# A change to a kernel

A Trainium2 kernel in raw Bass for eight cores. Each change is traced through the code before it is run; then its result is given, and at the end why.

## The inputs

From the reference program:

~~~python
D_MODEL = 1024
BATCH = 1
SEQ = 512
DEPTH = 1
HEAD_DIM = 128
GDN_HEADS = 4
GDN_QK = GDN_HEADS * HEAD_DIM
GDN_V = GDN_HEADS * HEAD_DIM
GDN_CONV = 4
GDN_CHUNK = 64
NSA_HEADS = 4
NSA_KV_GROUPS = 1
NSA_HPG = NSA_HEADS // NSA_KV_GROUPS
NSA_Q = NSA_HEADS * HEAD_DIM
NSA_KV = NSA_KV_GROUPS * HEAD_DIM
CMP_LEN = 32
CMP_STRIDE = 16
SLC_BLOCK = 64
SLC_TOPK = 16
WINDOW = 512
NSA_Q_BLOCK = 64
FORCE_SCORE = 1.0e4
MEM_LEN = 256
XA_HEADS = 4
XA_HEAD_DIM = D_MODEL // XA_HEADS
D_FF = ((8 * D_MODEL // 3 + 255) // 256) * 256
ROPE_THETA = 10000.0
LN_EPS = 1e-5
RMS_EPS = 1e-6
NEG = -1.0e30
ATTN_SCALE = HEAD_DIM ** -0.5
DN_ALPHA = (2 * DEPTH) ** 0.25
DN_BETA = (8 * DEPTH) ** -0.25
IN_SPLITS = (3 * GDN_QK, GDN_V, GDN_HEADS, GDN_HEADS, NSA_Q, 6 * NSA_KV, 3 * NSA_HEADS, D_MODEL, D_MODEL)
N_IN = sum(IN_SPLITS)
kernel_name = "hybrid_gdn_nsa_deepnorm_block"
~~~

The reference program's inputs, by name, type and shape, before any split over the cores:

~~~text
x: float32 [1, 512, 1024]
mem: float32 [1, 256, 1024]
positions: int32 [1, 512]
w_in: float32 [1, 1024, 5396]
gdn_conv_w: float32 [1, 4, 1536]
gdn_a_log: float32 [1, 4]
gdn_dt_bias: float32 [1, 4]
gdn_norm_w: float32 [1, 128]
cmp_pos_k: float32 [1, 32, 128]
cmp_pos_v: float32 [1, 32, 128]
cmp_k_w1: float32 [1, 4096, 128]
cmp_k_w2: float32 [1, 128, 128]
cmp_v_w1: float32 [1, 4096, 128]
cmp_v_w2: float32 [1, 128, 128]
w_up_gdn: float32 [1, 512, 1024]
w_up_nsa: float32 [1, 512, 1024]
w_mix_out: float32 [1, 1024, 1024]
ln1_g: float32 [1, 1024]
ln1_b: float32 [1, 1024]
xa_wq: float32 [1, 1024, 1024]
xa_wk: float32 [1, 1024, 1024]
xa_wv: float32 [1, 1024, 1024]
xa_wo: float32 [1, 1024, 1024]
ln2_g: float32 [1, 1024]
ln2_b: float32 [1, 1024]
ffn_w_gate: float32 [1, 1024, 2816]
ffn_w_up: float32 [1, 1024, 2816]
ffn_w_down: float32 [1, 2816, 1024]
ln3_g: float32 [1, 1024]
ln3_b: float32 [1, 1024]
~~~

## The kernel

This version passes the check below. Parts that the changes do not touch are left out, as marked.

~~~python
from contextlib import ExitStack
import numpy as np
import concourse.bass as bass
from concourse import mybir
F32 = mybir.dt.float32
BF16 = mybir.dt.bfloat16
F32R = mybir.dt.float32r
I32 = mybir.dt.int32
ALU = mybir.AluOpType
ACT = mybir.ActivationFunctionType
AX_X = mybir.AxisListType.X
NCORES = 8
P = 128
S, D, ML = 512, 1024, 256
T = S // NCORES
OWN = S - T
KD = D // P
R = S // P
H = 4
HD = 128
XH = 4
XD = D // XH
FF = 2816
FH = FF // 2
JF = FH // P
FB, FA = (512, 512, 384), (0, 512, 1024)
# ... lines 27 to 32 stand in the diff
GDN_CONV = 4
CMP_LEN, CMP_STRIDE = 32, 16
N_CMP = S // CMP_STRIDE - CMP_LEN // CMP_STRIDE + 1
ALPHA = 2.0 ** 0.25
COL_QG, COL_K, COL_V, COL_Z = 0, H * HD, 2 * H * HD, 3 * H * HD
COL_A = 4 * H * HD
COL_QN = COL_A + 2 * H
COL_KV6 = COL_QN + H * HD
COL_GN = COL_KV6 + 6 * HD
COL_GA = COL_GN + 3 * H
COL_GB = COL_GA + D
C_IDENT, C_UPPER, C_ONES, C_PAIR, C_LEVEL = 0, P, 2 * P, 3 * P, 4 * P
# ... lines 45 to 54 left out
C_END = C_ROWS + 8
# ... lines 56 to 69 left out
STREAM += [(name, i) for name, loads in (("upb", 2), ("upa", 2), ("mix", 4), ("xq", 4), ("xk", 4),
                                         ("xv", 4), ("xo", 4), ("ff", 3 * KD), ("down", JF)) for i in range(loads)]
PLACE = {load: n for n, load in enumerate(STREAM)}
N_RING_STREAM = PLACE["ff", 0]
NRING = 6
FRESH = {("cmp", 1): 6, ("mix", 2): 8, ("mix", 3): 7, ("xq", 1): 9, ("xq", 2): 10, ("xq", 3): 11, ("xk", 0): 12, ("xk", 1): 13,
         ("xk", 2): 14, ("xk", 3): 15, ("xv", 0): 16, ("xv", 1): 17, ("xv", 2): 18, ("xv", 3): 19, ("ff", 11): 20}
HELD = {("ff", 12): ("upa", 0)}
NSLOT = NRING + len(FRESH)
def slots_in_order():
    slot, before, oldest = [], [], 0
    for n, load in enumerate(STREAM):
# ... lines 82 to 84 left out
        elif load in HELD:
# ... lines 86 to 93 left out
    return slot, before, [slot[:n].count(slot[n]) + 1 for n in range(len(STREAM))]
SLOT, BEFORE, TURN = slots_in_order()
class Chain:
    def __init__(self, eng, sem):
        self.eng, self.sem, self.n = eng, sem, 0
    def do(self, ins):
        self.n += 1
        ins.then_inc(self.sem, 1)
    def wait(self):
        self.eng.wait_ge(self.sem, self.n)
# ... lines 104 to 110 stand in the diff
            return ctx.enter_context(nc.semaphore(name))
        KB = 1024
        base = 16512
        def reg(name, shape, at_kb, dt=F32):
            n = 4 * int(np.prod(shape[1:]))
            assert base + int(at_kb * KB) + n <= nc.sbuf_usable_end, (name, at_kb)
            return nc.alloc_sbuf_tensor_at(name, shape, dt, offset=base + int(at_kb * KB))
        cst = reg("cst", [P, C_END], 0)
        vecT = cst[:, C_VEC:C_VEC + 113]
        small = reg("small", [P, 352], 7.75)
# ... lines 121 to 123 left out
        RT, AT = 17.25, 65.25
# ... lines 125 to 132 left out
        GT = BT + 28
# ... lines 134 to 200 left out
        xn = reg("xn", [P, 512], AT + 36)
# ... lines 202 to 205 left out
        mT = reg("mT", [P, KD, ML], GT)
# ... lines 207 to 216 left out
        mN = slots[SLOT[PLACE["upa", 0]]].rearrange("p (m d) -> p m d", m=2)
        def sm(a, n):
            return small[:, a:a + n]
        dtb, alog, abg = cst[:, C_DTB:C_DTB + 4], cst[:, C_ALOG:C_ALOG + 4], sm(8, 80)
# ... lines 221 to 230 left out
        def const(c, n=P):
            return cst[:, c:c + n]
        ident, upper, ones, pair = const(C_IDENT), const(C_UPPER), const(C_ONES), const(C_PAIR)
# ... lines 234 to 236 left out
        banks = ctx.enter_context(nc.psum_tensor("banks", [P, 8, 512], F32))
        pb = [banks[:, n, :] for n in range(8)]
        x_loaded = [sem(f"x{n}_loaded") for n in range(5)]
        first_loaded, second_loaded = sem("first_loaded"), sem("second_loaded")
        slot_loaded = [sem(f"slot{n}_loaded") for n in range(NSLOT)]
        ring_used = sem("ring_used")
        cst_loaded, xown_loaded, mem_loaded, ln_rows, ln_gain, out_stored = (sem(k) for k in (
            "cst_loaded", "xown_loaded", "mem_loaded", "ln_rows", "ln_gain", "out_stored"))
        zeroed = sem("zeroed")
        g_spread, sums_made, sums_hi, sums_lo, pick_done = (sem(k) for k in (
            "g_spread", "sums_made", "sums_hi", "sums_lo", "pick_done"))
        own_cut = sem("own_cut")
        x_hi, x_lo, w_hi, w_lo, win_ps, win_out = (sem(k) for k in ("x_hi", "x_lo", "w_hi", "w_lo", "win_ps", "win_out"))
        act_chain, dve_chain = sem("act_chain"), sem("dve_chain")
        abg_loaded, abg_t, abg_tcopied, abg_ps, abg_copied = (
            sem(k) for k in ("abg_loaded", "abg_t", "abg_tcopied", "abg_ps", "abg_copied"))
        rope_arg, rope_act, rope_done = sem("rope_arg"), sem("rope_act"), sem("rope_done")
        pads_zero, conv_done, kv_silu = sem("pads_zero"), sem("conv_done"), sem("kv_silu")
        sq_done, sq_ps, ss_done = (sem(k) for k in ("sq_done", "sq_ps", "ss_done"))
        scal_dve, scal_act, g_ready, gc_ps, gc_done = (sem(k) for k in ("scal_dve", "scal_act", "g_ready", "gc_ps", "gc_done"))
        k_ps, v_tps, kn_done, vn_done = (sem(k) for k in ("k_ps", "v_tps", "kn_done", "vn_done"))
        own_out, own_turn_ps, own_turned, qn_roped = (sem(k) for k in ("own_out", "own_turn_ps", "own_turned", "qn_roped"))
        qrn_done, q_l2, qdec_done = (sem(k) for k in ("qrn_done", "q_l2", "qdec_done"))
        win_roped, blk_done, hc4_done, h_ps, h_done, kc_done, vs_ps, vs_done = (sem(k) for k in (
            "win_roped", "blk_done", "hc4_done", "h_ps", "h_done", "kc_done", "vs_ps", "vs_done"))
        gcb_ps, dmin_done, expq_done, dexp_done, dmask_done, kq_ps, attn_done, kk_ps, a2_done = (sem(k) for k in (
            "gcb_ps", "dmin_done", "expq_done", "dexp_done", "dmask_done", "kq_ps", "attn_done", "kk_ps", "a2_done"))
        a2_odd, x_odd = sem("a2_odd"), sem("x_odd")
        x_zero, diag_cut, blk_inv = sem("x_zero"), sem("diag_cut"), sem("blk_inv")
        diag_back = sem("diag_back")
        z_ps, zi_done, x_ps, xi_done, y_ps, yi_done, wt_ps, wt_done = (sem(k) for k in (
            "z_ps", "zi_done", "x_ps", "xi_done", "y_ps", "yi_done", "wt_ps", "wt_done"))
        v_ps, v_done, st_ps, st_done, o_ps, osq_done, orn_done, oa_done = (sem(k) for k in (
            "v_ps", "v_done", "st_ps", "st_done", "o_ps", "osq_done", "orn_done", "oa_done"))
# ... lines 271 to 283 stand in the diff
        def head(h, n=P):
            return slice(h * n, (h + 1) * n)
        def chunk(c):
            return slice(c * P, (c + 1) * P)
        def part(p):
            return slice(256 * p, 256 * p + 256)
        def odd(t, l):
            return t.rearrange("p (q two b) -> p q two b", two=2, b=1 << l)[:, :, 1, :]
        def even(t, l):
            return t.rearrange("p (q two b) -> p q two b", two=2, b=1 << l)[:, :, 0, :]
# ... lines 294 to 320 left out
        def _(sp):
            def load(n):
                name, i = STREAM[n]
                if BEFORE[n] is not None:
                    old, old_i = STREAM[BEFORE[n]]
                    if old == "win":
                        sp.wait_ge(w_lo, split_after(2 * old_i + 1))
                    else:
                        sp.wait_ge(ring_used, used(old, old_i))
                if name == "ff":
                    src = ffn_main[i // 3 * 2 + i % 3] if i % 3 < 2 else ffn_rest[i // 3]
                else:
                    src = ffn_down[i] if name == "down" else stream[n]
                sp.dma_start(slots[SLOT[n]][:, 0:src.shape[-1]], src).then_inc(slot_loaded[SLOT[n]], 16)
            def loads(first, end):
                for n in range(PLACE[first], PLACE[end]):
                    load(n)
            def x_part(n):
                sp.dma_start(xraw[:, X_PARTS[n]:X_PARTS[n + 1], :], xT[:, X_PARTS[n]:X_PARTS[n + 1], :]).then_inc(x_loaded[n], 16)
            def w_part(p, done):
                cols = slice(2 * P * W_PARTS[p], 2 * P * W_PARTS[p + 1])
                sp.dma_start(slots[0][:, cols], stream[0][:, cols]).then_inc(done, 16)
# ... lines 343 to 350 left out
            sp.dma_start(abg_w[:, :, :], w_abg).then_inc(abg_loaded, 16)
            load(1)
            sp.dma_start(posi[:, :], pos[0].partition_broadcast(P)).then_inc(cst_loaded, 16)
            sp.dma_start(w2s[:, :, :], w2).then_inc(cst_loaded, 16)
            sp.dma_start(cst[:, :], table).then_inc(cst_loaded, 16)
            load(2)
            loads(("q", 0), ("cmp", 1))
            sp.wait_ge(v_tps, H)
            loads(("cmp", 1), ("mix", 2))
            sp.wait_ge(win_ps, N_WIN - 1)
            load(PLACE["mix", 2])
            sp.wait_ge(kq_ps, 1)
            loads(("mix", 3), ("xq", 1))
            sp.wait_ge(z_ps, 2 * H)
            load(PLACE["xq", 1])
            sp.wait_ge(vs_ps, 2)
            load(PLACE["xq", 2])
            sp.wait_ge(qn_roped, 1)
            sp.wait_ge(kc_done, 3)
            load(PLACE["xq", 3])
            sp.wait_ge(z_ps, H * len(LEVELS))
            load(PLACE["xk", 0])
            sp.wait_ge(own_turned, 3)
            sp.wait_ge(wt_ps, H)
            load(PLACE["xk", 1])
            sp.wait_ge(st_ps, R - 1)
            load(PLACE["xk", 2])
            sp.wait_ge(v_ps, R)
            loads(("xk", 3), ("xv", 2))
# ... lines 380 to 389 stand in the diff
            loads(("ff", 12), ("down", 0))
            for j in range(JF):
                load(PLACE["down", j])
            for p in range(2):
                sp.wait_ge(ln_done, 4 + p + 1)
                sp.dma_start(out[:, part(p)], xn[:, part(p)]).then_inc(out_stored, 16)
            sp.wait_ge(out_stored, 32)
        @block.gpsimd
        def _(pool):
            for part_of_x in range(5):
# ... lines 400 to 421 left out
            pool.dma_start(mT[:, :, :], memT).then_inc(mem_loaded, 16)
            pool.wait_ge(z_ps, H * len(LEVELS))
            pool.dma_start(xown[:, :], x_own).then_inc(xown_loaded, 16)
        @block.tensor
        def _(pe):
            mm, turn = nc.tensor.matmul, nc.tensor.transpose
# ... lines 428 to 439 left out
            def window_step(n, k):
                (hi, lo), c, ps = w_buffers(n), chunk(k), tile_bank(n)
# ... lines 442 to 459 left out
            def half_load(bank, lhsT, name, i, first, last_load):
# ... lines 461 to 465 left out
                last.then_inc(ring_used, 1)
            def parted(name, w, lhsT, first, last):
                order = [(p, k) for p in range(2) for k in range(2)] if last else [(p, k) for k in range(2) for p in range(2)]
                for p, k in order:
                    for hf in range(2):
                        at = 1024 * k + 512 * hf + 256 * p
                        ins = mm(pb[PAIR[name][p]][head(hf, T), part(p)], lhsT(k), w[:, at:at + 256], start=first and k == 0,
                                 stop=last and k == 1)
                    if last and (p, k) == (0, 1):
                        ins.then_inc(half_done, 1)
                ins.then_inc(ring_used, 1)
            def wait_turned(n, p):
                pe.wait_ge(turn_done, 2 * (n - 1) + p + 1)
            def halves(bank, lhsT, name, loads):
                for i in range(loads):
                    half_load(bank, lhsT, name, i, 0, loads - 1)
            def parted_halves(lhsT, name, loads, turned=None, on_residual=False):
                for i in range(loads):
# ... lines 484 to 500 stand in the diff
                if name == "q":
                    w = ring_wait(name, i)
                    for k in range(4):
                        last = mm(pb[4][0:T + GDN_CONV - 1, :], xo[:, 4 * i + k, :], w[:, 512 * k:512 * k + 512],
                                  start=i == 0 and k == 0, stop=i == 1 and k == 3)
                    last.then_inc(ring_used, 1)
                else:
                    half_load({"zn": 5, "ga": 6, "gb": 7}[name], own, name, i, 0, 3)
            def turn_keys(h):
                pe.wait_ge(*((kv_silu, 1), (abg_copied, 3), (kn_done, 2), (kn_done, 4))[h])
# ... lines 511 to 513 left out
                for c in range(R):
                    last = turn(pb[2 + h % 2][:, chunk(c)], kvT[:, h, chunk(c)], ident)
                last.then_inc(k_ps, 1)
            def turn_values(h):
# ... lines 518 to 520 left out
                for c in range(R):
                    last = turn(pb[2 + h % 2][:, chunk(c)], kvT[:, H + h, chunk(c)], ident)
# ... lines 523 to 528 left out
            def keys_keys(h):
                pe.wait_ge(*((expq_done, 3), (expq_done, 4), (a2_done, 1), (a2_done, 2))[h])
                for c in range(R):
                    last = mm(pb[2 + h % 2][:, chunk(c)], kvT[:, h, chunk(c)], kvT[:, h, chunk(c)], start=True, stop=True)
                last.then_inc(kk_ps, 1)
            def own_turns():
                n = T + GDN_CONV - 1
                pe.wait_ge(own_out, 1)
                for h in range(H):
                    last = turn(pb[4][:, head(h)][:, 0:n], qraw[0:n, head(h)], ident[0:n, 0:n])
                last.then_inc(own_turn_ps, 1)
                pe.wait_ge(own_out, 2)
                for h in range(H):
                    last = turn(pb[5][:, head(h)], znraw[:, head(h)], ident)
                last.then_inc(own_turn_ps, 1)
            def compress(half):
                w = [ring_wait("cmp", 2 * half + n) for n in range(2)]
                for l in range(16):
                    for n in range(2):
                        g = 2 * n + l % 2
                        last = mm(pb[4][head(g, 32), 0:P], blk[:, n, 16 * half + l, :], w[n][:, chunk(l)],
                                  start=half == 0 and l < 2, stop=half == 1 and l >= 14)
                        if l == 15:
                            last.then_inc(ring_used, 1)
            pe.wait_ge(zeroed, 2)
            for _ in range(16):
# ... lines 555 to 565 left out
            for c in range(R):
                mm(pb[3][:, head(c, 20)], abgT[:, chunk(c)], groups, start=True, stop=True)
# ... lines 568 to 618 left out
            for h in range(H):
                last = mm(pb[2][:, head(h, T)], kvT[:, h, chunk(R - 1)], qn[:, h, :], start=True, stop=True)
# ... lines 621 to 627 left out
            def half_products(n, h):
                for c in range(R):
                    last = mm(pb[5][head(c % 2, T), head(2 * h + c // 2, T)], A2Todd[LEVELS[n]][:, h, c, :],
                              even(Xinv[:, h, chunk(c)], LEVELS[n]), start=True, stop=True)
                last.then_inc(z_ps, 1)
            def turn_odd(n, k, h):
                pe.wait_ge(x_odd, H * n + k + 1)
                for m in range(2):
                    last = turn(pb[h][:, chunk(m)], Xodd[:, h, 2 * m:2 * m + 2, :].rearrange("p c j -> p (c j)"), ident)
                last.then_inc(y_ps, 1)
            def merge(n, k, h):
                pe.wait_ge(yi_done, H * n + k + 1)
                pe.wait_ge(zi_done, H * n + k + 1)
                for m in range(2):
                    last = mm(pb[h][:, chunk(m)], Yodd[:, h, m, :], Zodd[:, h, m, :, :].rearrange("p g j -> p (g j)"),
                              start=True, stop=True)
                last.then_inc(x_ps, 1)
            def turn_branch_values(n):
                pe.wait_ge(own_out, 3 + n)
                for c in range(R):
                    last = turn(pb[6 + n][:, chunk(c)], nsaT[:, 2 + n, chunk(c)], ident)
# ... lines 649 to 683 left out
            for h in range(H):
                pe.wait_ge(xi_done, H + h + 1)
                for c in range(R):
                    last = turn(pb[h][:, chunk(c)], Xinv[:, h, chunk(c)], ident)
# ... lines 688 to 693 left out
            for h in range(H):
                pe.wait_ge(yi_done, 2 * H + h + 1)
                for c in range(R):
                    last = mm(pb[h][T:P, head(c, T)], A2T[:, h, c * P + T:(c + 1) * P], even(Xinv[:, h, chunk(c)], 6),
# ... lines 698 to 709 left out
            for h in range(H):
                pe.wait_ge(yi_done, 3 * H + h + 1)
                for c in range(1, R):
                    last = mm(pb[h][:, chunk(c)], kdec[:, h, chunk(c)], Yinv[:, h, chunk(c)], start=True, stop=True)
                last.then_inc(wt_ps, 1)
            def turn_probs(i):
                pe.wait_ge(s_p, i + 1)
                for k in range(R):
                    last = turn(pb[4 + i][:, chunk(k)], pn[:, i, chunk(k)], ident)
                last.then_inc(pt_ps, 1)
            def v_intra(c):
                if c >= 2:
                    pe.wait_ge(v_done, 2 * (c - 1))
                for h in range(H):
                    last = mm(pb[c % 2][:, head(h)], Yinv[:, h, chunk(c)], vnat[:, h, chunk(c)],
# ... lines 725 to 727 left out
            def branch(b, ks):
                pe.wait_ge(pt_done, 2 * b + 2)
                for k in ks:
                    last = mm(ob, vn[:, b, chunk(k)], pT[:, b, k, :], start=False, stop=(b, k) == (1, R - 1))
# ... lines 732 to 735 left out
            for c in range(R):
                if c:
                    for h in range(H):
                        if h % 2 == 0:
                            pe.wait_ge(st_done, 2 * (c - 1) + h // 2 + 1)
                        last = mm(pb[c % 2][:, head(h)], wTneg[:, h, chunk(c)], state[:, h, :], start=False,
                                  stop=h == H - 1)
                    last.then_inc(v_ps, 1)
                if c == 0:
                    pe.wait_ge(cs_p, 2)
                    for g in range(2):
                        last = turn(pb[3][0:32, chunk(g)], pc[:, g, :], ident)
# ... lines 748 to 753 left out
                if c < R - 1:
                    for h in range(H):
                        if h % 2 == 0:
                            pe.wait_ge(v_done, 2 * c + h // 2 + 1)
                        last = mm(pb[2][:, head(h)], ktail[:, h, chunk(c)], vnew[:, h, :], start=True, stop=True)
# ... lines 759 to 765 left out
                mm(pb[3][:, head(h, T)], state[:, h, :], q_dec[:, h, :], start=h == 0, stop=False)
            pe.wait_ge(v_done, 2 * R)
            for h in range(H):
                last = mm(pb[3][:, head(h, T)], vnew[:, h, :], attn[:, h, :], start=False, stop=h == H - 1)
            last.then_inc(o_ps, 1)
            branch(1, range(R)).then_inc(ob_ps, 1)
            pe.wait_ge(osq_done, 2)
            mm(pb[1][:, 0:H * T], ones, o_sq.rearrange("p h t -> p (h t)"), start=True, stop=True).then_inc(sq_ps, 1)
            open_sums("mix")
            pe.wait_ge(ob_done, 1)
# ... lines 776 to 781 stand in the diff
            def norm_rows(n, v):
                rows = slice(32 * (n - 1), 32 * (n - 1) + KD)
                for j in range(4):
                    for hf in range(2):
                        pick = ident[rows, rows][:, 4 * hf + j:4 * hf + j + 1].to_broadcast([KD, T])
                        last = mm(pb[NORM_BANKS[n - 1][v]][head(hf, T), chunk(j)], pick,
                                  cst[rows, C_NORMS + P * v:C_NORMS + P * (v + 1)], start=True, stop=True)
                last.then_inc(ln_rows, 1)
            def norm_turn(n, bank_pair):
                norm_rows(n, 0)
# ... lines 792 to 800 stand in the diff
            turn_halves((3, 7), xqH, halves_out, 1)
            def turn_qk(h):
                pe.wait_ge(qk_done, h + 1)
                for j in range(4):
                    last = turn(pb[h][:, chunk(j)], qkH[:, h, chunk(j)], ident)
                last.then_inc(qkt_ps, 1)
            def mem_scores(g):
                for k in range(KD):
                    last = mm(pb[4 + g][:, 0:ML], qkT[:, k, 2 * g:2 * g + 2, :].rearrange("p h t -> p (h t)"), mT[:, k, :],
                              start=k == 0, stop=k == KD - 1)
                last.then_inc(s_ps, 1)
            def turn_px(g):
                pe.wait_ge(s_p, 4 + g + 1)
                for m in range(2):
                    last = turn(pb[7][:, chunk(m)], px[:, g, chunk(m)], ident)
                last.then_inc(pt_ps, 1)
            def mix_memory(g, ks):
                pe.wait_ge(pt_done, 4 + g + 1)
                for k in ks:
                    for m in range(2):
                        at = (k % 2) * ML + g * P
                        last = mm(pb[k // 2][:, at:at + P], mN[:, m, chunk(k)], pxT[:, m, chunk(g)], start=m == 0, stop=m == 1)
                    if g == 1 and k % 2:
                        last.then_inc(pm_ps, 1)
# ... lines 825 to 830 stand in the diff
            pe.wait_ge(qkt_done, 2)
            mem_scores(0)
            turn_qk(3)
# ... lines 834 to 840 stand in the diff
            mix_memory(0, range(4, KD))
            mix_memory(1, range(KD))
            for n in range(4):
                w = ring_wait("xv", n)
                pe.wait_ge(pm_done, n + 1)
                order = [(c, k) for c in range(2) for k in range(2)] if n == 3 else [(c, k) for k in range(2) for c in range(2)]
                for c, k in order:
                    i = 2 * n + k
                    for hf in range(2):
                        h = 2 * hf + c
                        last = mm(pb[PAIR["xv"][c]][head(hf, T), part(c)], pmT[:, i, head(h, T)],
                                  w[:, 1024 * k + XD * h:1024 * k + XD * h + XD], start=i == 0, stop=i == KD - 1)
                    if n == 3 and (c, k) == (0, 1):
                        last.then_inc(half_done, 1)
                last.then_inc(ring_used, 1)
            turn_halves((0, 1), yH, halves_out, 2)
            pe.wait_ge(residual_put, 4)
# ... lines 858 to 860 left out
            for k in range(KD):
                x = xnT[:, k % 4, k // 4, :]
                for i in range(3):
                    if 3 * k + i in (0, 2):
                        wait_turned(TURN_N2, (3 * k + i) // 2)
                    w = ring_wait("ff", 3 * k + i)
# ... lines 867 to 876 left out
                    last.then_inc(ring_used, 1)
            for i in range(3):
                pe.wait_ge(ff_done, i + 1)
                for j in range(4 * i, min(4 * i + 4, JF)):
                    last = turn(pb[HT_BANK[i]][:, chunk(j % 4)], hH[:, chunk(j)], ident)
                last.then_inc(ht_ps, 1)
            pe.wait_ge(residual_put, 6)
# ... lines 884 to 890 left out
        def _(act):
            ch = Chain(act, act_chain)
            act.wait_ge(zeroed, 2)
            act.activation(warm, zeros[:, 0:1], ACT.Copy)
            def w_high(n):
# ... lines 896 to 901 left out
                act.activation(w_buffers(n)[0], tile_weights(n), ACT.Copy).then_inc(w_hi, 1)
            def first_high(p):
                act.wait_ge((first_loaded, second_loaded, slot_loaded[0])[p], 16)
                raw, hi, _ = first_weights(p)
                act.activation(hi, raw, ACT.Copy).then_inc(w_hi, 1)
            def tile_out(n):
                act.wait_ge(win_ps, n + 1)
                if n < 2 * H:
# ... lines 910 to 912 left out
                    act.activation(pads[:, n % 4, 16:16 + S], tile_bank(n), ACT.Copy).then_inc(win_out, 1)
                else:
                    act.activation(nsaT[:, NSA_AT[n - 2 * H], :], tile_bank(n), ACT.Copy).then_inc(win_out, 1)
# ... lines 916 to 918 left out
            for k in range(KD):
# ... lines 920 to 922 left out
                act.activation(xh[:, k, :], xraw[:, k, :], ACT.Copy).then_inc(x_hi, 1)
# ... lines 924 to 928 left out
            act.activation(abgT[:, :], pb[2], ACT.Copy).then_inc(abg_tcopied, 1)
# ... lines 930 to 932 left out
            act.activation(pick_r[:, :, :], cst[:, C_ROWS + 4:C_ROWS + 8].unsqueeze(2).to_broadcast([P, H, P]), ACT.Copy)\
# ... lines 934 to 950 left out
            def key_squares(h):
# ... lines 952 to 954 left out
                for c in range(R):
                    u = c * H + h
                    last = act.activation(squared[:, c, :], pb[2 + h % 2][:, chunk(c)], ACT.Square, accum_out=ss[:, u:u + 1])
# ... lines 958 to 964 left out
            act.activation(sums_r[:, :], sums.rearrange("p c i -> p (c i)"), ACT.Copy).then_inc(sums_hi, 1)
# ... lines 966 to 976 left out
            act.wait_ge(ring_used, used("q", 1))
            act.activation(qraw[0:T + GDN_CONV - 1, :], pb[4][0:T + GDN_CONV - 1, :], ACT.Copy).then_inc(own_out, 1)
            act.wait_ge(ring_used, used("zn", 3))
            act.activation(znraw[:, :], pb[5], ACT.Copy).then_inc(own_out, 1)
# ... lines 981 to 983 left out
            act.activation(qrT, pb[4].rearrange("p (h t) -> p h t", h=H)[:, :, 0:T + GDN_CONV - 1], ACT.Copy).then_inc(own_turned, 1)
            act.wait_ge(own_turn_ps, 2)
            act.activation(znT, pb[5].rearrange("p (h t) -> p h t", h=H), ACT.Copy).then_inc(own_turned, 1)
# ... lines 987 to 1007 left out
            for a in range(2):
                out_piece, in_piece = diag_pieces(a)
                act.activation(out_piece, in_piece, ACT.Copy).then_inc(diag_cut, 1)
# ... lines 1011 to 1013 left out
            for a in range(2):
                out_piece, in_piece = inverse_pieces(a)
                act.activation(out_piece, in_piece, ACT.Copy).then_inc(blk_inv, 1)
            act.wait_ge(ring_used, used("cmp", 3))
            act.activation(hc4[:, :], pb[4][:, 0:P], ACT.Copy).then_inc(hc4_done, 1)
            tile_out(13)
            def odd_turned(n, k, h):
                act.wait_ge(y_ps, H * n + k + 1)
                act.activation(Yodd[:, h, :, :].rearrange("p n i -> p (n i)"), pb[h][:, 0:2 * P], ACT.Copy).then_inc(yi_done, 1)
            for h in range(H):
                odd_turned(0, h, h)
            act.wait_ge(ring_used, used("ga", 3))
            act.activation(gA[:, :], pb[6], ACT.Sigmoid).then_inc(own_out, 1)
            act.wait_ge(ring_used, used("gb", 3))
            act.activation(gB[:, :], pb[7], ACT.Sigmoid).then_inc(own_out, 1)
            act.activation(zT[:, :, :], znT[:, :, 0:T], ACT.Silu).then_inc(own_turned, 1)
            def branch_values(n):
                act.wait_ge(vs_ps, n + 1)
                act.activation(vn[:, n, :], pb[6 + n], ACT.Copy).then_inc(vs_done, 1)
# ... lines 1033 to 1039 left out
            for h in range(H):
                act.wait_ge(y_ps, 2 * H + h + 1)
                act.activation(Yinv[:, h, :], pb[h], ACT.Copy).then_inc(yi_done, 1)
# ... lines 1043 to 1054 left out
            for h in range(H):
                act.wait_ge(wt_ps, h + 1)
                act.activation(wTneg[:, h, P:S], pb[h][:, P:S], ACT.Copy, scale=-1.0).then_inc(wt_done, 1)
            score_exp(3)
            def probs_turned(i):
                act.wait_ge(pt_ps, i + 1)
                act.activation(pT[:, i // 2, :, chunk(i % 2)], pb[4 + i].rearrange("p (k q) -> p k q", k=R), ACT.Copy)\
                   .then_inc(pt_done, 1)
            act.wait_ge(ct_ps, 1)
            act.activation(pcT[:, :], pb[3][0:32, 0:2 * P], ACT.Copy).then_inc(ct_done, 1)
# ... lines 1065 to 1069 left out
            act.activation(oT[:, :, :], o3, ACT.Copy).then_inc(osq_done, 1)
            act.activation(o_sq[:, :, :], o3, ACT.Square).then_inc(osq_done, 1)
            act.wait_ge(ob_ps, 1)
            act.activation(obT[:, :, :], pb[4][:, 0:2 * P].rearrange("p (h t) -> p h t", h=H), ACT.Copy).then_inc(ob_done, 1)
            act.wait_ge(sq_ps, 2)
            act.activation(o_sq[:, :, :], pb[1][:, 0:H * T].rearrange("p (h t) -> p h t", h=H), ACT.Sqrt,
                           scale=1.0 / HD, bias=eps_rms).then_inc(orn_done, 1)
            def residual(name, old):
                for p in range(2):
                    act.activation(pb[PAIR[name][p]][:, part(p)], old[:, part(p)], ACT.Copy, scale=ALPHA).then_inc(residual_put, 1)
            def turned(n, tile, bank_pair):
                for p in range(2):
                    act.wait_ge(turn_ps, 2 * (n - 1) + p + 1)
# ... lines 1083 to 1091 stand in the diff
                act.activation(gain_rows[:, :], pb[NORM_BANKS[n - 1][0]], ACT.Copy).then_inc(ln_gain, 1)
                act.wait_ge(ln_var, n)
                act.activation(lnsd, lnd, ACT.Sqrt, bias=eps_ln).then_inc(ln_std, 1)
            std(1)
            turned(TURN_N1, xnT, (1, 5))
            def parts_out(name, tile):
                for p in range(2):
                    if p == 0:
                        act.wait_ge(half_done, PART_OF[name])
                    else:
                        act.wait_ge(ring_used, used(name, 3))
                    act.activation(tile[:, part(p)], pb[PAIR[name][p]][:, part(p)], ACT.Copy).then_inc(halves_out, 1)
            parts_out("xq", xqH)
            turned(TURN_Q, xqT, (3, 7))
            qk5 = qkT.rearrange("p (f j) h t -> p j f h t", f=2)
            def qk_out(h):
                act.wait_ge(ring_used, used("xk", h))
                act.activation(qkH[:, h, :], pb[4 + h], ACT.Copy).then_inc(qk_done, 1)
            def qk_turned(h):
                act.wait_ge(qkt_ps, h + 1)
                act.activation(qk5[:, :, :, h, :], pb[h].rearrange("p (j f t) -> p j f t", j=4, f=2),
                               ACT.Copy).then_inc(qkt_done, 1)
            for h in range(XH):
                qk_out(h)
                if h:
                    qk_turned(h - 1)
            qk_turned(XH - 1)
            for g in range(2):
                act.wait_ge(s_max, 4 + g + 1)
                act.activation(px[:, g, :], pb[4 + g][:, 0:ML], ACT.Exp, bias=xst[:, g:g + 1], scale=XD ** -0.5,
                               accum_out=xst[:, 2 + g:3 + g]).then_inc(s_exp, 1)
                act.wait_ge(pt_ps, 4 + g + 1)
# ... lines 1124 to 1137 stand in the diff
                act.activation(silu_t[:, FA[b]:FA[b] + FB[b]], pb[FF_BANK[0][b]][:, 0:FB[b]], ACT.Silu).then_inc(ff_silu, 1)
            for i in range(3):
                act.wait_ge(ht_ps, i + 1)
                n = min(4, JF - 4 * i)
                act.activation(hT[:, 4 * i:4 * i + n, :, :].rearrange("p j f t -> p (j f t)"), pb[HT_BANK[i]][:, 0:n * P],
                               ACT.Copy).then_inc(ht_done, 1)
            std(3)
        @block.vector
        def _(dve):
            ch = Chain(dve, dve_chain)
# ... lines 1148 to 1227 left out
            dve.tensor_tensor(sums[:, :, :], pb[2][:, P:2 * P].unsqueeze(1).to_broadcast([P, R, P]),
                              cst[:, C_ROWS:C_ROWS + R].unsqueeze(2).to_broadcast([P, R, P]), ALU.mult).then_inc(sums_made, 1)
# ... lines 1230 to 1262 left out
            def decay_min(h):
                dve.wait_ge(gcb_ps, h + 1)
                for c in range(R):
                    u = c * H + h
                    last = dve.tensor_scalar(decay[:, h, chunk(c)], pb[2 + h % 2][:, chunk(c)], gcgl[:, u:u + 1], 0.0,
# ... lines 1268 to 1298 left out
            def matrices(h):
                dve.wait_ge(dmask_done, h + 1)
                dve.wait_ge(kk_ps, h + 1)
                for c in range(R):
                    u = c * H + h
                    last = dve.scalar_tensor_tensor(out=A2T[:, h, chunk(c)], in0=pb[2 + h % 2][:, chunk(c)],
                                                    scalar=beta[:, u:u + 1], in1=decay[:, h, chunk(c)], op0=ALU.mult, op1=ALU.mult)
# ... lines 1306 to 1315 left out
            def inverse_of_blocks():
                half_of = [cst[:, C_HALF + n:C_HALF + n + 1] for n in range(4)]
# ... lines 1318 to 1379 left out
            dve.wait_ge(ring_used, used("cmp", 3))
# ... lines 1381 to 1410 left out
            def spread(n, h):
                dve.wait_ge(z_ps, H * n + H)
                dve.tensor_tensor(Zodd[:, h, :, :, :],
                                  pb[5][:, chunk(h)].rearrange("p (n j) -> p n j", n=2).unsqueeze(2).to_broadcast([P, 2, 2, T]),
# ... lines 1415 to 1461 left out
            for c in range(R):
# ... lines 1463 to 1465 left out
                for p in range(2):
                    two = slice(2 * p, 2 * p + 2)
                    dve.tensor_tensor(vnew[:, two, :], pb[c % 2][:, part(p)].rearrange("p (h d) -> p h d", h=2),
                                      beta[:, c * H + 2 * p:c * H + 2 * p + 2].unsqueeze(2).to_broadcast([P, 2, HD]),
                                      ALU.mult).then_inc(v_done, 1)
                if c < R - 1:
                    probs(c + 1)
                    dve.wait_ge(st_ps, c + 1)
                    for p in range(2):
                        two = slice(2 * p, 2 * p + 2)
                        ps = pb[2][:, part(p)].rearrange("p (h d) -> p h d", h=2)
# ... lines 1477 to 1484 left out
            dve.wait_ge(orn_done, 1)
# ... lines 1486 to 1491 left out
            dve.wait_ge(ring_used, used("upb", 1))
            dve.wait_ge(own_out, 4)
            ch.link(dve.tensor_tensor(yH[:, :], gB[:, :], pb[5], ALU.mult))
            for p in range(2):
                if p == 0:
                    dve.wait_ge(half_done, PART_OF["upa"])
                else:
                    dve.wait_ge(ring_used, used("upa", 1))
                ch.link(dve.tensor_tensor(gA[:, part(p)], gA[:, part(p)], pb[PAIR["upa"][p]][:, part(p)], ALU.mult))
                dve.tensor_tensor(yH[:, part(p)], yH[:, part(p)], gA[:, part(p)], ALU.add).then_inc(y_done, 1)
            def norm(n, name, last_load):
                gain, shift = gain_rows[:, :], pb[NORM_BANKS[n - 1][1]]
                rows = [pb[PAIR[name][p]][:, part(p)] for p in range(2)]
                dve.wait_ge(half_done, PART_OF[name])
                ch.do(dve.bn_stats(lnst[:, 0:6], rows[0]))
                dve.wait_ge(ring_used, used(name, last_load))
# ... lines 1508 to 1518 left out
                def centred(p):
                    ch.do(dve.scalar_tensor_tensor(out=xn[:, part(p)], in0=rows[p], scalar=lnpm[:, 0:1], in1=gain[:, part(p)],
                                                   op0=ALU.subtract, op1=ALU.mult))
                def scaled(p):
                    dve.scalar_tensor_tensor(out=xn[:, part(p)], in0=xn[:, part(p)], scalar=lnrs, in1=shift[:, part(p)],
                                             op0=ALU.mult, op1=ALU.add).then_inc(ln_done, 1)
                centred(0)
                if n == 3:
                    centred(1)
                dve.wait_ge(ln_std, n)
                ch.do(dve.reciprocal(lnrs, lnsd))
                dve.wait_ge(ln_rows, 2 * n)
                ch.wait()
                scaled(0)
                if n < 3:
                    centred(1)
# ... lines 1535 to 1540 stand in the diff
                dve.tensor_scalar(xst[:, g:g + 1], xst[:, 6 + g:7 + g], -XD ** -0.5, None, ALU.mult).then_inc(s_max, 1)
                dve.wait_ge(s_exp, 4 + g + 1)
                ch.link(dve.reciprocal(xst[:, 4 + g:5 + g], xst[:, 2 + g:3 + g]))
                dve.tensor_scalar(px[:, g, :], px[:, g, :], xst[:, 4 + g:5 + g], None, ALU.mult).then_inc(s_p, 1)
            for i in range(4):
                dve.wait_ge(pm_ps, i + 1)
                dve.tensor_copy(pmT[:, 2 * i:2 * i + 2, :].rearrange("p k q -> p (k q)"), pb[i]).then_inc(pm_done, 1)
            norm(2, "xo", 3)
            for b in range(3):
                dve.wait_ge(ring_used, used("ff", 3 * KD - 2 + b // 2))
# ... lines 1551 to 1554 left out
def constant_table(core, vecs, dt_bias, a_log, norms):
# ... lines 1556 to 1558 left out
    for v, a in enumerate(norms):
        rows, at = 32 * (v // 2), C_NORMS + P * (v % 2)
        t[rows:rows + KD, at:at + P] = a.reshape(KD, P)
# ... lines 1562 to 1568 left out
    half = np.arange(P) % 2
    for n in range(2):
        t[:, C_HALF + n], t[:, C_HALF + 2 + n] = half == n, -1.0 * (half == n)
# ... lines 1572 to 1574 left out
    before = S - (core + 1) * T
# ... lines 1576 to 1585 left out
    half = P // 2
    inv = np.float32(10000.0) ** (-np.arange(half, dtype=np.float32) / np.float32(half))
    t[:, C_INVF] = np.concatenate([inv, inv])
    t[:, C_SGN] = np.where(np.arange(P) < half, 1.0, -1.0)
    t[:, C_EPSQ], t[:, C_EPSRMS], t[:, C_EPSLN] = RMS_EPS * P, RMS_EPS, LN_EPS
    return t
def in_halves(a):
    return np.ascontiguousarray(np.concatenate([a[:, :D // 2], a[:, D // 2:]], axis=0))
def weight_stream(w_in, cmp_k_w1, cmp_v_w1, w_up_gdn, w_up_nsa, w_mix_out, xa_wq, xa_wk, xa_wv, xa_wo):
    def rows(w):
        k = w.shape[0] // P
        return w.reshape(k // 2, 2, P, D).transpose(0, 2, 1, 3).reshape(k // 2, P, 2 * D)
    kv6 = w_in[:, COL_KV6:COL_KV6 + 6 * HD].reshape(D, 6, HD)[:, [0, 1, 2, 4, 3, 5]].reshape(D, 6 * HD)
    window = np.concatenate([w_in[:, COL_K:COL_V + H * HD], kv6], axis=1)
    window = window.reshape(KD, P, N_WIN // 2, 2, P).transpose(2, 1, 3, 0, 4)
    by_chunk = window[0][:, ::-1].transpose(0, 2, 1, 3).reshape(P, 2 * D)
    window = window.reshape(N_WIN // 2, P, 2 * D)
    window[0] = by_chunk
    q = w_in[:, 0:H * HD].reshape(2, 4, P, 512).transpose(0, 2, 1, 3).reshape(2, P, 2048)
    zn = np.concatenate([w_in[:, COL_Z:COL_Z + H * HD], w_in[:, COL_QN:COL_QN + H * HD]], axis=1)
    cmp = np.stack([cmp_k_w1, cmp_v_w1]).reshape(2, 2, 16, P, P).transpose(1, 0, 3, 2, 4).reshape(4, P, 2048)
    loads = {"win": window, "q": q, "zn": rows(zn), "ga": rows(w_in[:, COL_GA:COL_GA + D]),
             "gb": rows(w_in[:, COL_GB:COL_GB + D]), "cmp": cmp, "upb": rows(w_up_nsa), "upa": rows(w_up_gdn),
             "mix": rows(w_mix_out), "xq": rows(xa_wq), "xk": rows(xa_wk.T), "xv": rows(xa_wv), "xo": rows(xa_wo)}
    return np.ascontiguousarray(np.stack([loads[name][i] for name, i in STREAM[:N_RING_STREAM]]))
def kernel(x, mem, positions, w_in, gdn_conv_w, gdn_a_log, gdn_dt_bias, gdn_norm_w, cmp_pos_k, cmp_pos_v,
# ... lines 1612 to 1615 left out
    x, mem, positions, w_in = (np.asarray(a) for a in (x, mem, positions, w_in))
    w = w_in[0]
    stream = weight_stream(w, *(np.asarray(a)[0] for a in (cmp_k_w1, cmp_v_w1, w_up_gdn, w_up_nsa, w_mix_out, xa_wq, xa_wk,
                                                           xa_wv, xa_wo)))
    gate, up, down = (np.asarray(a)[0] for a in (ffn_w_gate, ffn_w_up, ffn_w_down))
    halves = [a.reshape(KD, P, 2, FH) for a in (gate, up)]
    wide = np.stack([a[..., 0:1024].reshape(KD, P, 2, 2, 512).transpose(0, 1, 3, 2, 4) for a in halves], axis=1)
    ffn_main = np.ascontiguousarray(wide.reshape(2 * KD, P, 2048))
    ffn_rest = np.ascontiguousarray(np.stack([a[..., 1024:] for a in halves], axis=2).reshape(KD, P, 4 * FB[2]))
    ffn_down = np.ascontiguousarray(down.reshape(2, JF, P, D).transpose(1, 2, 0, 3).reshape(JF, P, 2 * D))
    logits = np.concatenate([w[:, COL_A:COL_A + 2 * H], w[:, COL_GN:COL_GN + 3 * H]], axis=1)
    norms = [np.asarray(a)[0] for a in (ln1_g, ln1_b, ln2_g, ln2_b, ln3_g, ln3_b)]
    shared = {
        "w_abg": np.ascontiguousarray(np.pad(logits, ((0, 0), (0, 12))).reshape(KD, P, 32).transpose(1, 0, 2)),
# ... lines 1630 to 1636 stand in the diff
    in_maps = []
    for core in range(NCORES):
        end = (core + 1) * T
        window = np.zeros((S, D), x.dtype)
        window[S - end:] = x[0, :end]
        places = np.zeros((1, S), positions.dtype)
        places[:, S - end:] = positions[:, :end]
        in_maps.append({
# ... lines 1645 to 1651 stand in the diff
    out = nc.dram_tensor("out", (P, D // 2), F32, kind="ExternalOutput").ap()
    build(nc, *args, out)
    res = run_bass_kernel_spmd(nc, in_maps, core_ids=list(range(NCORES)))
    rows = []
    for core in range(NCORES):
        o = res.results[core]["out"]
        rows.append(np.concatenate([o[:T], o[T:]], axis=1))
    return np.concatenate(rows, axis=0)[None]
~~~

## The check

Each version is built for the chip and then run in the instruction-level simulator with its race detector on. The run must end, and the outputs must be finite and agree with the reference within bounds. A version can fail by a data race, a semaphore race, a deadlock, NaN or inf, wrong values, a read of memory that it has not written, or a refusal by the build. The simulator fills memory that was never written with NaN and refuses most reads of bytes that still belong to an earlier tile. The race detector takes semaphore waits and drains, with what follows from them, as order. Queue order serves between TensorE's matmuls and transposes, except in the row-tile case below; on another engine it does not order a compute instruction's write after an earlier compute instruction's read, whatever the distance. It also counts as data races, when nothing orders them, two engines on one PSUM bank and 32-partition quadrant, reads included; two matmuls from different row tiles of one tiling mode into one bank and quadrant; and two Pool instructions in which different Q7 cores both read or both write the same 16 partitions, the cores being counted from each operand's start partition. A wait on an engine's compute instruction covers its earlier compute instructions. Most reads of SBUF or PSUM bytes last written under another tensor's name are refused, padding included.

## Change 1, to the kernel above

~~~diff
--- before.py
+++ after.py
@@ -27,6 +27,7 @@
 FF_BANK, HT_BANK = ((3, 4, 5), (0, 1, 2)), (3, 0, 1)
 NORM_BANKS, STAT_BANK = ((2, 3), (4, 7), (2, 3)), (6, 2, 0)
 PAIR = {"upa": (6, 2), "mix": (0, 7), "xq": (2, 0), "xv": (7, 4), "xo": (6, 5), "down": (7, 6)}
+MEMORY_ORDER = ((0, 0), (1, 0), (0, 1), (1, 1))
 PART_OF = {name: n + 1 for n, name in enumerate(("upa", "mix", "xq", "xv", "xo", "down"))}
 NEG = -1.0e30
 LN_EPS, RMS_EPS = 1e-5, 1e-6
@@ -104,7 +105,7 @@
     def link(self, ins):
         self.do(ins)
         self.wait()
-def build(nc, xT, x_own, pos, w_abg, stream, ffn_main, ffn_rest, ffn_down, w2, memT, mem, table, out):
+def build(nc, xT, x_own, pos, w_abg, stream, ffn_main, ffn_rest, ffn_down, w2, memT, table, out):
     ctx = ExitStack()
     with ctx:
         def sem(name):
@@ -271,13 +272,13 @@
         cs_ps, cs_sub, cs_exp, cs_p, ct_ps, ct_done = (sem(k) for k in ("cs_ps", "cs_sub", "cs_exp", "cs_p", "ct_ps", "ct_done"))
         s_ps, s_masked, s_max, s_exp, s_p, pt_ps, pt_done, ob_ps, ob_done = (sem(k) for k in (
             "s_ps", "s_masked", "s_max", "s_exp", "s_p", "pt_ps", "pt_done", "ob_ps", "ob_done"))
-        y_done, sums_open, residual_put = (sem(k) for k in ("y_done", "sums_open", "residual_put"))
+        y_done, aside_ps, residual_put = (sem(k) for k in ("y_done", "aside_ps", "residual_put"))
         turn_ps, turn_done = sem("turn_ps"), sem("turn_done")
         TURN_Y, TURN_N1, TURN_Q, TURN_O, TURN_N2 = 1, 2, 3, 4, 5
         ln_stat, ln_ps, ln_var, ln_std, ln_done = (sem(k) for k in ("ln_stat", "ln_ps", "ln_var", "ln_std", "ln_done"))
         halves_out, qk_done, qkt_ps, qkt_done = (sem(k) for k in ("halves_out", "qk_done", "qkt_ps", "qkt_done"))
         pm_ps, pm_done = sem("pm_ps"), sem("pm_done")
-        memory_rows, half_done = sem("memory_rows"), sem("half_done")
+        memory_turned, half_done = sem("memory_turned"), sem("half_done")
         ff_silu, ff_done, ht_ps, ht_done = (sem(k) for k in ("ff_silu", "ff_done", "ht_ps", "ht_done"))
         def used(name, i):
             return sum(load[0] != "win" for load in STREAM[:PLACE[name, i] + 1])
@@ -380,10 +381,7 @@
             sp.wait_ge(pt_ps, 4)
             load(PLACE["xv", 2])
             sp.wait_ge(ob_ps, 1)
-            loads(("xv", 3), ("ff", 0))
-            sp.wait_ge(ring_used, used("upa", 0))
-            sp.dma_start(mN, mem).then_inc(memory_rows, 16)
-            loads(("ff", 0), ("ff", 11))
+            loads(("xv", 3), ("ff", 11))
             sp.wait_ge(s_ps, 6)
             load(PLACE["ff", 11])
             sp.wait_ge(pm_ps, 4)
@@ -484,17 +482,24 @@
                     if turned and i < 2:
                         wait_turned(turned, i)
                     parted(name, ring_wait(name, i), lambda k: lhsT(2 * i + k), i == 0 and not on_residual, i == loads - 1)
+            def turn_memory(batch, outs):
+                m, half = MEMORY_ORDER[batch]
+                for j in range(4):
+                    last = turn(outs[j], mT[:, 4 * half + j, chunk(m)], ident)
+                last.then_inc(aside_ps, 1)
             def open_sums(name):
                 for p in range(2):
                     last = mm(pb[PAIR[name][p]][:, part(p)], zero_b[:, 0:1].to_broadcast([P, P]),
                               zero_b[:, 0:1].to_broadcast([P, 256]), start=True, stop=False)
-                last.then_inc(sums_open, 1)
+                last.then_inc(aside_ps, 1)
+            def turn_half(bank_pair, src, ready, n, p):
+                pe.wait_ge(ready, 2 * (n - 1) + p + 1)
+                for j in range(2):
+                    last = turn(pb[bank_pair[p]][:, chunk(j)], src[:, chunk(2 * p + j)], ident)
+                last.then_inc(turn_ps, 1)
             def turn_halves(bank_pair, src, ready, n):
                 for p in range(2):
-                    pe.wait_ge(ready, 2 * (n - 1) + p + 1)
-                    for j in range(2):
-                        last = turn(pb[bank_pair[p]][:, chunk(j)], src[:, chunk(2 * p + j)], ident)
-                    last.then_inc(turn_ps, 1)
+                    turn_half(bank_pair, src, ready, n, p)
             def own(k):
                 return xo[:, k, GDN_CONV - 1:]
             def own_load(name, i):
@@ -776,6 +781,9 @@
             halves(5, lambda h: obT[:, h, :], "upb", 2)
             pe.wait_ge(oa_done, 1)
             parted_halves(lambda h: oT[:, h, :], "upa", 2)
+            pe.wait_ge(mem_loaded, 16)
+            pe.wait_ge(orn_done, 1)
+            turn_memory(0, [pb[1][:, chunk(j)] for j in range(4)])
             turn_halves((3, 4), yH, y_done, 1)
             pe.wait_ge(residual_put, 2)
             parted_halves(lambda k: yT[:, k % 4, k // 4, :], "mix", 4, turned=TURN_Y, on_residual=True)
@@ -792,9 +800,16 @@
                 pe.wait_ge(ln_stat, n)
                 mm(pb[STAT_BANK[n - 1]][:, 0:2], pair, lnag, start=True, stop=True).then_inc(ln_ps, 1)
                 norm_rows(n, 1)
-                if n < 3:
-                    for _ in range(3 - n):
-                        mm(pb[bank_pair[0]][:, 0:256], ident, cst[:, 0:256], start=True, stop=True)
+                if n == 1:
+                    pe.wait_ge(turn_done, 2)
+                    turn_memory(1, [pb[4][:, chunk(j)] for j in range(4)])
+                    pe.wait_ge(memory_turned, 1)
+                    turn_memory(2, [pb[b][:, 256 + P * j:384 + P * j] for b in bank_pair for j in range(2)])
+                    turn_half(bank_pair, xn, ln_done, n, 0)
+                    turn_memory(3, [pb[6][:, chunk(j)] for j in range(4)])
+                    turn_half(bank_pair, xn, ln_done, n, 1)
+                elif n == 2:
+                    mm(pb[bank_pair[0]][:, 0:256], ident, cst[:, 0:256], start=True, stop=True)
                     turn_halves(bank_pair, xn, ln_done, n)
             norm_turn(1, (1, 5))
             parted_halves(lambda k: xnT[:, k % 4, k // 4, :], "xq", 4, turned=TURN_N1)
@@ -825,6 +840,7 @@
             for h in range(XH):
                 if h < 2:
                     wait_turned(TURN_Q, h)
+                pe.wait_ge(memory_turned, (2, 4, 5, 5)[h])
                 half_load(4 + h, lambda k: xqT[:, k % 4, k // 4, :], "xk", h, h, h)
                 if h:
                     turn_qk(h - 1)
@@ -834,7 +850,6 @@
             pe.wait_ge(qkt_done, 4)
             mem_scores(1)
             turn_px(0)
-            pe.wait_ge(memory_rows, 16)
             mix_memory(0, range(4))
             turn_px(1)
             open_sums("xo")
@@ -1083,9 +1098,12 @@
                     act.activation(tile[:, 2 * p:2 * p + 2, :, :].rearrange("p j f t -> p (j f t)"),
                                    pb[bank_pair[p]][:, 0:256], ACT.Copy).then_inc(turn_done, 1)
             act.wait_ge(xown_loaded, 16)
-            act.wait_ge(sums_open, 1)
+            act.wait_ge(aside_ps, 1)
             residual("mix", xown)
             turned(TURN_Y, yT, (3, 4))
+            act.wait_ge(aside_ps, 2)
+            act.wait_ge(ring_used, used("upa", 0))
+            act.activation(mN[:, 0, 0:512], pb[1], ACT.Copy).then_inc(memory_turned, 1)
             def std(n):
                 act.activation(warm, eps_ln, ACT.Sqrt)
                 act.wait_ge(ln_rows, 2 * n - 1)
@@ -1124,14 +1142,14 @@
                 act.activation(pxT[:, :, chunk(g)], pb[7][:, 0:ML].rearrange("p (m q) -> p m q", m=2),
                                ACT.Copy).then_inc(pt_done, 1)
             act.wait_ge(ln_done, 2)
-            act.wait_ge(sums_open, 2)
+            act.wait_ge(aside_ps, 6)
             residual("xo", xn)
             parts_out("xv", yH)
             turned(TURN_O, yT, (0, 1))
             std(2)
             turned(TURN_N2, xnT, (3, 2))
             act.wait_ge(ln_done, 4)
-            act.wait_ge(sums_open, 3)
+            act.wait_ge(aside_ps, 7)
             residual("down", xn)
             for b in range(3):
                 act.wait_ge(ring_used, used("ff", 3 * KD - 3 + b // 2 * 2))
@@ -1535,6 +1553,13 @@
                     ch.wait()
                 scaled(1)
             norm(1, "mix", 3)
+            dve.wait_ge(aside_ps, 3)
+            dve.tensor_copy(mN[:, 1, 0:512], pb[4]).then_inc(memory_turned, 1)
+            dve.wait_ge(aside_ps, 4)
+            for p in range(2):
+                dve.tensor_copy(mN[:, 0, 512 + 256 * p:768 + 256 * p], pb[(1, 5)[p]][:, part(1)]).then_inc(memory_turned, 1)
+            dve.wait_ge(aside_ps, 5)
+            dve.tensor_copy(mN[:, 1, 512:1024], pb[6]).then_inc(memory_turned, 1)
             for g in range(2):
                 dve.wait_ge(s_ps, 4 + g + 1)
                 ch.link(dve.tensor_reduce(xst[:, 6 + g:7 + g], pb[4 + g][:, 0:ML], AX_X, ALU.max))
@@ -1630,7 +1655,6 @@
         "stream": stream, "ffn_main": ffn_main, "ffn_rest": ffn_rest, "ffn_down": ffn_down,
         "w2": np.ascontiguousarray(np.stack([np.asarray(cmp_k_w2)[0], np.asarray(cmp_v_w2)[0]], axis=1)),
         "memT": np.ascontiguousarray(mem[0].T.reshape(KD, P, ML).transpose(1, 0, 2)),
-        "mem": np.ascontiguousarray(mem[0].reshape(2, P, D).transpose(1, 0, 2)),
     }
     vecs = np.concatenate([np.asarray(gdn_conv_w)[0].reshape(-1, P), np.asarray(cmp_pos_k)[0], np.asarray(cmp_pos_v)[0],
                            np.asarray(gdn_norm_w)], axis=0)
@@ -1645,7 +1669,7 @@
             "xT": np.ascontiguousarray(window.T.reshape(KD, P, S).transpose(1, 0, 2)),
             "x_own": in_halves(x[0, end - T:end]), "pos": places, **shared, "table": constant_table(core, vecs, np.asarray(gdn_dt_bias), np.asarray(gdn_a_log), norms)})
     nc = bacc.Bacc("TRN2", target_bir_lowering=False, num_devices=NCORES)
-    names = ("xT", "x_own", "pos", "w_abg", "stream", "ffn_main", "ffn_rest", "ffn_down", "w2", "memT", "mem",
+    names = ("xT", "x_own", "pos", "w_abg", "stream", "ffn_main", "ffn_rest", "ffn_down", "w2", "memT",
              "table")
     args = [nc.dram_tensor(n, in_maps[0][n].shape, mybir.dt.from_np(in_maps[0][n].dtype), kind="ExternalInput").ap()
             for n in names]
~~~

### Trace

1. The diff, in order:
 - `MEMORY_ORDER` is added: (chunk m, half) for four batches of memory transposes.
 - `build` and the host lose the `mem` input; `names` and `in_maps` both drop it.
 - `sums_open` becomes `aside_ps`; `memory_rows` becomes `memory_turned`.
 - SP loses the `mN` DMA with its `ring_used` wait on ("upa", 0), and the loads merge into `loads(("xv", 3), ("ff", 11))`.
 - PE gets `turn_memory`, and `turn_half` is split out of `turn_halves`.
 - Batch 0 goes to pb[1] before the TURN_Y turns. Batches 1, 2 and 3 go, inside `norm_turn(1)`, to pb[4], to the right halves of pb[1] and pb[5], and to pb[6].
 - The xk loop waits `memory_turned` at (2, 4, 5, 5), and the `memory_rows` wait goes.
 - ACT copies batch 0 to mN; its open-sums waits become 1, 6 and 7.
 - DVE copies batches 1, 2 (two instructions) and 3 after `norm(1)`.

2. Counts of `aside_ps`. All increments are on PE: `open_sums("mix")` 1, batch 0 gives 2, batches 1 to 3 give 3, 4, 5, `open_sums("xo")` 6, and the "down" opening 7. ACT waits 1, 2, 6, 7 and DVE waits 3, 4, 5. These agree, given that "down" is the remaining opening.

3. Counts of `memory_turned`. ACT adds 1; DVE adds 1 + 2 + 1, total 5. Could DVE's first increment satisfy PE's wait for 1 in place of ACT's? DVE's copies follow `norm(1)`, which has `dve.wait_ge(ln_std, n)`. ACT issues the increment of `ln_std` in `std(1)`, after the batch 0 copy, and a wait on an engine's compute instruction covers its earlier compute instructions. So the ACT increment is always first. The xk waits then read: 2 = pb[4] copied, 4 = pb[1] and pb[5] copied, 5 = pb[6] copied, matching xk's banks 4, 5, 6.

4. Batch 0 on pb[1]. The last earlier users are the sums-of-squares matmul and ACT's Sqrt read of `pb[1][:, 0:H * T]`, which increments `orn_done`. PE waits `orn_done` 1 first. `mT` is covered by `pe.wait_ge(mem_loaded, 16)`. ACT's copy waits `aside_ps` 2 and `used("upa", 0)`, so the slot behind `mN` is no longer being read as weights. `mN` is a view of the slot, so the name is the same. The slot's next load is ("ff", 12), which stays behind `sp.wait_ge(pm_ps, 4)`.

5. Batch 1 on pb[4]. TURN_Y used (3, 4); `pe.wait_ge(turn_done, 2)` follows both ACT evacuations. DVE's copy waits `aside_ps` 3. The next printed writer of pb[4] is xk load 0, behind `memory_turned` 2. Closed.

6. Batch 3 on pb[6]. The statistic of norm 1 sits in pb[6][:, 0:2], and DVE or ACT reads it before `ln_done` 1. `turn_half(..., 0)` waits `ln_done` 1 before PE reaches batch 3. DVE copies after `aside_ps` 5, and xk load 2 waits for 5. Also closed.

7. Deadlock? PE in `norm_turn(1)` waits `ln_stat`, then `turn_done` 2, then `memory_turned` 1 (ACT, before `std(1)`), then `ln_done` 1. ACT's batch 0 copy needs only `aside_ps` 2, issued before TURN_Y. `norm(1)` on DVE needs `ln_rows` 2, issued by `norm_rows(n, 1)` before these new waits. Batches 1 to 3 need nothing from DVE beyond `ln_done`. No cycle.

8. Batch 2 on pb[1] and pb[5]. It writes `pb[b][:, 256 + P * j:384 + P * j]` for b in (1, 5), columns 256 to 511. Before it, `memory_turned` 1 shows that ACT has read batch 0 from pb[1]. The next PE lines are
 `turn_half(bank_pair, xn, ln_done, n, 0)`, which writes pb[1][:, 0:256], then batch 3, then `turn_half(..., 1)`, which writes pb[5][:, 0:256].
 DVE meanwhile reads `pb[(1,5)[p]][:, part(1)]`, columns 256 to 511 of the same banks. The columns are disjoint, but bank and quadrants are the same; the Trainium skill's page on PSUM says that two engines collide per bank and quadrant whatever the columns.

9. Is there an order between these? DVE's p = 0 copy waits only `aside_ps` 4, which batch 2 posts before the `turn_half` for p = 0. That wait says nothing of the later write of pb[1]. In the other direction `turn_half(..., 0)` waits only `ln_done` 1, posted by `scaled(0)`, well before DVE's copies. `turn_half(..., 1)` waits `ln_done` 2, posted by `scaled(1)`, also before them. PE's first wait on `memory_turned` above 1 is in the xk loop. So PE's write of pb[1][:, 0:256] and DVE's read of pb[1][:, 256:512] have no wait in either direction. The same holds for pb[5].

10. Could `aside_ps` 5 rescue it? Batch 3 posts it after the first `turn_half`, but DVE waits for 5 only after both batch 2 copies. It orders nothing for them.

11. The ACT side repeats the conflict. `turned(TURN_N1, xnT, (1, 5))` reads `pb[bank_pair[p]][:, 0:256]` after `turn_ps`. DVE reads the other half of pb[1] and pb[5], and neither waits on the other. Read against read on one bank counts as well.

12. Remaining places. In `norm_turn(2)` the filler matmul count of 1 equals the former 3 - n. `norm_turn(3)` gets no fillers, as before. The removed `memory_rows` wait is replaced by `memory_turned` 5 in the xk loop, which precedes `mix_memory`. Copies from PSUM to SBUF on ACT and DVE have one PSUM input each and are legal if the slot dtype is plain. The indices of `MEMORY_ORDER` match the copies: batch 1 is m = 1 half 0, batch 2 is m = 0 half 1, batch 3 is m = 1 half 1.

13. The one fault found is the bank sharing in pb[1] and pb[5]: PE writes and ACT reads of the left halves against DVE reads of the right halves, without any semaphore between them. It does not depend on a rare schedule for a detector that works from waits. Values and counts otherwise look right, so the forecast is a data race reported at batch 2 of the memory turns.

Verdict before the run: it fails with a data race (chance of passing: 10 in 100).

### Result

The version failed with a data race.

~~~text
PsumBankConflict: PSUM bank conflict (core 0): DVE READ(banks) and the earlier PE WRITE(banks) both use PSUM bank 1, partitions 0-31, and nothing orders them: the earlier instruction is PE instruction #863 and engine DVE is only synchronized with PE instructions through #861.
Prior Instruction I-1470 :  PE Matmult out=[dt.float32@banks_set+640:[[4096, 128], [1, 128]]] in=[dt.float32@cst_49_set:[[1950, 128], [1, 128]], dt.float32@xn_133_set+128:[[512, 128], [1, 128]]] start_tensor_calc=True stop_tensor_calc=True is_transpose=True tile_size=(128, 128) tile_position=(0, 0)  update:S[turn_ps]++1
Current Instruction I-2913 : DVE TensorCopy wait:S[aside_ps]>=4 out=[dt.float32@slot1_147_set+512:[[2048, 128], [1, 256]]] in=[dt.float32@banks_set+768:[[4096, 128], [1, 256]]]  update:S[memory_turned]++1
~~~

## Trying a fix

Steps 8 to 11 found it: I-1470, PE #863, ends `turn_half(..., 0)` at bank column 128; I-2913 reads bank 1 from column 256 after `aside_ps` 4, PE #861. `memory_turned` 3 must precede the first turn, 4 the second (bank 5); ACT follows through `turn_ps`.

~~~diff
--- before.py
+++ after.py
@@ -806,6 +806,8 @@
                     pe.wait_ge(memory_turned, 1)
                     turn_memory(2, [pb[b][:, 256 + P * j:384 + P * j] for b in bank_pair for j in range(2)])
+                    pe.wait_ge(memory_turned, 3)
                     turn_half(bank_pair, xn, ln_done, n, 0)
                     turn_memory(3, [pb[6][:, chunk(j)] for j in range(4)])
+                    pe.wait_ge(memory_turned, 4)
                     turn_half(bank_pair, xn, ln_done, n, 1)
                 elif n == 2:
~~~

The PE writes, and the ACT reads behind `turn_ps`, now follow the DVE copies of both banks. ACT adds 1 to `memory_turned`, then DVE adds 2, 3 and 4 in order. Those copies need `aside_ps` 3 and 4, posted before the new waits, and `norm(1)`, which needs nothing later from PE, so no cycle appears. The remaining risk is a hidden fault in left-out lines, such as an unseen reader of a borrowed bank. Chance of passing: 88 in 100.

The patched version passed the check.

The run confirms that waits for `memory_turned` 3 and 4 clear the reported conflict without a deadlock; it does not test each wait alone, and the patched version was not run on a chip. The patch cures the fault. It gives up the overlap of the first turn with the end of `norm(1)` and the copy of pb[4]. A DVE wait for `turn_done` 4 before the batch 2 copies would likely serve too.

## Why change 1 failed

The rule that decides is the checker's: two engines on one PSUM bank and 32-partition quadrant need an order, reads included. The Trainium skill's PSUM page states it for the hardware whatever the columns. Before the change no copy by DVE of the right halves of pb[1] and pb[5] stood beside the turns and ACT's reads there, so `ln_done`, `turn_ps` and `turn_done` were enough. A chip would be harmed if the accesses overlap: that page measures errors and wrong read data.

The trace in hindsight. The forecast before the run was right. Steps 8 and 9 decided it: `aside_ps` 4 is posted before the turn into the left half of pb[1], and no wait runs the other way. One word of step 7 is too strong: ACT's batch 0 copy does not need "only" `aside_ps` 2, since it also waits `ring_used` for ("upa", 0), which PE posts before batch 0, and stands in ACT's queue behind `turned(TURN_Y, yT, (3, 4))`, whose turns PE issues before `norm_turn(1)`; the answer of no cycle stands. Step 2 ("given that "down" is the remaining opening") and step 6 (the reader of the statistic in pb[6]) rest on left-out lines; step 12 assumes the slot dtype. The result confirms the pb[1] write and read pair. The pb[5] pair and step 11's ACT reads against DVE reads are not in the message, so they stay likely; the patched version orders both, because PE issues each turn behind the DVE copy of its bank and ACT reads after `turn_ps`.

To carry over. When a change parks a second result in the free columns of a PSUM bank that another stage still writes and reads, check the waits between every two engines by bank and quadrant, including the writes issued after the semaphore the copy waits on.
